# A change to a kernel

A Trainium2 kernel in Tile. Each change is traced through the code before it is run; then its result is given, and at the end why.

## The inputs

From the reference program:

~~~python
D_MODEL = 1024
BATCH = 1
SEQ = 512
DEPTH = 2
GRID_W = 64
CTX_LEN = 256
N_BRANCH = 4
MIX_W = D_MODEL // 2
HEAD_DIM = 64
S5_GROUP_CH = 16
S5_GROUPS = MIX_W // S5_GROUP_CH
S5_STATE = 64
S5_DT_MIN = 1e-3
S5_DT_MAX = 1e-1
CONV_W = 3
NA_HEADS = MIX_W // HEAD_DIM
NA_ROWS = 8
NA_COLS = 16
GQA_Q_HEADS = MIX_W // HEAD_DIM
GQA_KV_HEADS = 2
GQA_KV_W = GQA_KV_HEADS * HEAD_DIM
ATTN_BLOCK = 128
WINDOW = 128
ROPE_BASE = 10000.0
ROPE_PAIRS = HEAD_DIM // 4
EPS = 1e-6
NEG_INF = -1e30
BRANCH_NAMES = ("s5", "conv", "na", "gqa")
PROJ_LAYOUT = (
    ("s5_u", MIX_W), ("s5_gate", MIX_W),
    ("conv_v", MIX_W), ("conv_b", MIX_W), ("conv_c", MIX_W), ("conv_gate", MIX_W),
    ("na_q", MIX_W), ("na_k", MIX_W), ("na_v", MIX_W), ("na_gate", MIX_W),
    ("gqa_q", MIX_W), ("gqa_k", GQA_KV_W), ("gqa_v", GQA_KV_W), ("gqa_gate", MIX_W),
    ("merge_s5", D_MODEL), ("merge_conv", D_MODEL), ("merge_na", D_MODEL), ("merge_gqa", D_MODEL),
)
~~~

The reference program's inputs, by name, type and shape:

~~~text
x: float32 [1, 512, 1024]
c: float32 [1, 1024]
ctx: float32 [1, 256, 1024]
c_ctx: float32 [1024]
norm_g: float32 [2, 1024]
w_ada: float32 [2, 1024, 3072]
b_ada: float32 [2, 3072]
w_in: float32 [2, 1024, 10496]
s5_a_re: float32 [2, 2, 32, 64]
s5_a_im: float32 [2, 2, 32, 64]
s5_log_dt: float32 [2, 2, 32]
s5_b_re: float32 [2, 2, 32, 64, 16]
s5_b_im: float32 [2, 2, 32, 64, 16]
s5_c_re: float32 [2, 2, 32, 16, 64]
s5_c_im: float32 [2, 2, 32, 16, 64]
s5_d: float32 [2, 32, 16]
s5_w_glu: float32 [2, 512, 512]
conv_w: float32 [2, 3, 512]
conv_b: float32 [2, 512]
na_q_g: float32 [2, 64]
na_k_g: float32 [2, 64]
na_rel_bias: float32 [2, 8, 15, 31]
gqa_q_g: float32 [2, 64]
gqa_k_g: float32 [2, 64]
gqa_sink: float32 [2, 8]
w_br: float32 [2, 4, 512, 1024]
w_out: float32 [2, 1024, 1024]
~~~

## The kernel

This version passes the check below. Parts that the changes do not touch are left out, as marked.

~~~python
# ... lines 1 to 5 stand in the diff
import concourse.tile as tile
from concourse import mybir
from concourse.bass_utils import run_bass_kernel_spmd
F32 = mybir.dt.float32
F32R = mybir.dt.float32r
AF = mybir.ActivationFunctionType
OP = mybir.AluOpType
PSUM = bass.MemoryType.PSUM
L = 2
D = 1024
SEQ = 512
CTX = 256
TOK = CTX + SEQ
NEG = -1e30
EPS = 1e-6
KD = D // 128
U_BR, U_OUT, U_GLU, N_UNITS = 82, 98, 106, 108
S5_U, S5_GATE, CV_V, CV_B, CV_C, CV_GATE = 0, 4, 8, 12, 16, 20
NA_Q, NA_K, NA_V, NA_GATE, GQ_Q, GQ_K, GQ_V, GQ_GATE, MERGE = 24, 28, 32, 36, 40, 44, 45, 46, 50
C_BADA, C_G, C_CONVB, C_CONVW, C_NAQ, C_NAK, C_GQQ, C_GQK, C_SINK, N_COLS = 0, 24, 32, 36, 48, 49, 50, 51, 52, 60
B_S5, B_CONV, B_NA, B_GQA = 0, 1, 2, 3
NA_KEYS = [(0, 2), (0, 3), (1, 4), (2, 4)]
Q = 8
NCH = TOK // Q
CC = CTX // Q
SG = 4
TWO_PI_4 = [1.5703125, 0.00048375129699707031, 7.5495336018e-08]
def layouts(x, c, ctx, c_ctx, norm_g, w_ada, b_ada, w_in, s5_a_re, s5_a_im, s5_log_dt,
# ... lines 34 to 37 left out
    xc = np.concatenate([ctx[0], x[0]], axis=0)
# ... lines 39 to 41 left out
    cols = np.zeros((L, 128, N_COLS), f)
# ... lines 43 to 46 left out
    for n, g in ((C_NAQ, na_q_g), (C_NAK, na_k_g), (C_GQQ, gqa_q_g), (C_GQK, gqa_k_g)):
        cols[:, :, n] = np.tile(g, (1, 2))
# ... lines 49 to 52 left out
    br = w_br.reshape(L, 4, 4, 128, 8, 128).transpose(0, 1, 4, 3, 2, 5)
    wu[:, 82:98] = br.reshape(L, 16, 2, 128, 4, 128).transpose(0, 1, 3, 2, 4, 5).reshape(L, 16, 128, 8, 128)
    wu[:, 98:106] = w_out.reshape(L, KD, 128, 8, 128).transpose(0, 3, 2, 1, 4)
    gl = s5_w_glu.reshape(L, 4, 128, 4, 128).transpose(0, 3, 2, 1, 4)
    wu[:, 106:108] = gl.reshape(L, 2, 2, 128, 4, 128).transpose(0, 1, 3, 2, 4, 5).reshape(L, 2, 128, 8, 128)
    a["wu"] = wu.reshape(L, N_UNITS, 128, D)
    sp = np.empty((L, 128, 3, 2, 32), f)
    for n, p in enumerate((s5_a_re, s5_a_im)):
        sp[:, :, n] = np.tile(p.transpose(0, 3, 1, 2), (1, 2, 1, 1))
# ... lines 62 to 73 left out
    r, cl = np.divmod(np.arange(128), 16)
    bias = np.full((L, 8, 4, 128, 384), NEG, f)
    for j, (k0, k1) in enumerate(NA_KEYS):
        qr, qc = r, j * 16 + cl
        kr = np.concatenate([r for _ in range(k0, k1)])
        kc = np.concatenate([b * 16 + cl for b in range(k0, k1)])
# ... lines 80 to 94 left out
    above = np.where(j <= i, f(0), f(NEG))
# ... lines 96 to 100 left out
    cos, sin = np.cos(ang).astype(f).T, np.sin(ang).astype(f).T
    k[:, 1285:1797] = np.tile(cos, (4, 1))
    k[:, 1797:2309] = np.concatenate([-sin, sin, -sin, sin], axis=0)
    a["kc"] = k
    return a
class Net:
    def __init__(self, tc, nc, ap, ctx, dbg):
        self.tc, self.nc, self.ap, self.dbg = tc, nc, ap, dbg
# ... lines 109 to 125 stand in the diff
    def t3(self, pool, name, tag=None, bufs=None, dt=F32):
        return pool.tile([128, TOK], dt, name=name, tag=tag or name, bufs=bufs)
    def unit(self, l, i):
        nc, p = self.nc, self.perm
        with self.tc.high_priority():
            raw = p.tile([128, D], F32, name="wraw", bufs=2)
            nc.sync.dma_start(raw, self.ap["wu"][l, i])
            hi = p.tile([128, D], F32R, name="whi", bufs=2)
            lo = p.tile([128, D], F32R, name="wlo", bufs=2)
            nc.scalar.copy(hi, raw)
            self.lo_eng.tensor_tensor(lo, raw, hi.bitcast(F32), op=OP.subtract)
        return hi, lo
# ... lines 138 to 141 left out
    def dense(self, w, k0, nk, xh, xl, parts):
        nc = self.nc
        out = {}
        for q in parts:
            s = slice(CTX, TOK) if q == "l" else slice(0, CTX)
            o = self.ps.tile([128, 512], F32, name="p" + q, bufs=2 if q == "l" else 1)
            out[q] = o[:, :s.stop - s.start]
            n = 0
            for k in range(nk):
                c = slice((k0 + k) * 128, (k0 + k + 1) * 128)
                for a, b in ((w[0], xh), (w[0], xl), (w[1], xh)):
                    nc.tensor.matmul(out[q], a[:, c], b[k][:, s], start=n == 0, stop=n == 3 * nk - 1)
                    n += 1
        return out
    def proj(self, l, i, parts):
        return self.dense(self.unit(l, i), 0, KD, self.hh, self.hl, parts)
    @staticmethod
    def span(parts):
        return slice(0 if "c" in parts else CTX, TOK if "l" in parts else CTX)
    @staticmethod
    def sl(q):
        return slice(CTX, TOK) if q == "l" else slice(0, CTX)
# ... lines 164 to 171 stand in the diff
            nc.sync.dma_start(cv, self.ap["cv"].rearrange("a b -> () a b").to_broadcast([128, 2, D]))
            nc.scalar.activation(sc, cv, AF.Tanh, scale=0.5)
            nc.vector.scalar_tensor_tensor(sc.rearrange("p a b -> p (a b)"), sc.rearrange("p a b -> p (a b)"), 1.0,
                                           cv.rearrange("p a b -> p (a b)"), op0=OP.add, op1=OP.mult)
            nc.vector.tensor_scalar(sc, sc, 0.5, None, op0=OP.mult)
        self.siluc = sc
    def adaln(self, l, pool, blocks, vecs):
        nc = self.nc
        if l not in self.mod:
            self.mod[l] = self.perm.tile([128, 24, 2], F32, name=f"mod{l}")
        m = self.mod[l]
        for b in blocks:
            w = pool.tile([128, D], F32, name="wada", bufs=2)
            nc.sync.dma_start(w, self.ap["wada"][l, b])
            for v in vecs:
                j = pool.tile([128, D], F32, name="wadaj", bufs=1)
                nc.vector.scalar_tensor_tensor(j, w, 1.0, self.siluc[:, v], op0=OP.mult, op1=OP.mult,
                                               accum_out=m[:, b, v:v + 1])
        s = slice(blocks[0], blocks[-1] + 1)
        badd = self.cols[:, l, C_BADA + s.start:C_BADA + s.stop]
        for v in vecs:
            nc.vector.tensor_tensor(m[:, s, v], m[:, s, v], badd, op=OP.add)
            if s.start == 8:
                nc.vector.scalar_tensor_tensor(m[:, s, v], m[:, s, v], 1.0, self.cols[:, l, C_G:C_G + 8],
                                               op0=OP.add, op1=OP.mult)
            if s.start == 16:
                nc.vector.tensor_scalar(m[:, s, v], m[:, s, v], 0.25, None, op0=OP.mult)
    def norm(self, l, pool, xs, q):
        nc = self.nc
        n = self.sl(q).stop - self.sl(q).start
        nb = n // 128
        v = 0 if q == "l" else 1
        sums = self.ps.tile([128, 512], F32, name="M")
        for k in range(KD):
            sq = pool.tile([128, 512], F32, name="nsq", bufs=2)[:, :n]
            nc.scalar.activation(sq, xs[k], AF.Square)
            if k == 0:
                keep = []
            keep.append(sq)
            for b in range(nb):
                nc.tensor.matmul(sums[:, b * 8 + k:b * 8 + k + 1], sq[:, b * 128:(b + 1) * 128], self.ones[:, 0:1],
                                 start=True, stop=True)
        t = pool.tile([128, 8], F32, name="ntiny", bufs=4)
        nc.vector.tensor_reduce(t[:, :nb], sums[:, :8 * nb].rearrange("p (b k) -> p b k", k=8),
                                axis=mybir.AxisListType.X, op=OP.add)
        nc.vector.tensor_scalar(t[:, :nb], t[:, :nb], 1.0 / D, EPS, op0=OP.mult, op1=OP.add)
        r = pool.tile([128, 8], F32, name="ntiny", bufs=4)
        nc.gpsimd.tensor_tensor(r[:, :nb], t[:, :nb], self.mhalf.to_broadcast([128, nb]), op=OP.pow)
        rb = self.ps.tile([128, 512], F32, name="T", bufs=2)
        for b in range(nb):
            nc.tensor.transpose(rb[:, b * 128:(b + 1) * 128], r[:, b:b + 1].to_broadcast([128, 128]), self.ident)
        rs = pool.tile([128, 512], F32, name="nrs", bufs=1)[:, :n]
        nc.scalar.copy(rs, rb[:, :n])
        m = self.mod[l]
        s = self.sl(q)
        for k in range(KD):
            h = pool.tile([128, 512], F32, name="nh", bufs=3)[:, :n]
            nc.gpsimd.tensor_tensor(h, xs[k], rs, op=OP.mult)
            nc.vector.tensor_scalar(h, h, m[:, 8 + k, v:v + 1], m[:, k, v:v + 1], op0=OP.mult, op1=OP.add)
            self.split(self.hh[k][:, s], self.hl[k][:, s], h)
    def new_h(self):
# ... lines 233 to 243 stand in the diff
        if scale == 1.0:
# ... lines 245 to 281 stand in the diff
            d = dst[:, self.sl(q)]
            if q == "l" and na:
                nc.scalar.copy(d.rearrange("p (b r c) -> p r b c", b=4, r=8),
                               z[q].rearrange("p (r b c) -> p r b c", r=8, b=4))
            else:
                nc.scalar.copy(d, z[q])
    def qk_unit(self, l, pool, blk, gain, parts, na, scale, stacks):
        nc = self.nc
        sp = self.span(parts)
# ... lines 291 to 299 stand in the diff
            c = (b0 + b) * 128
            nc.tensor.matmul(sums[:, 2 * b:2 * b + 2], sq[:, c:c + 128], self.blk1, start=True, stop=True)
        t = pool.tile([128, 12], F32, name="qtiny", bufs=4)
        s2 = 1.0 / (scale * scale)
# ... lines 304 to 313 stand in the diff
            rb = self.ps.tile([128, 512], F32, name="T", bufs=2)
            for b in range(s.start // 128, s.stop // 128):
                nc.tensor.transpose(rb[:, b * 128 - s.start:b * 128 - s.start + 128],
# ... lines 317 to 323 stand in the diff
            nc.gpsimd.tensor_tensor(n[:, s], n[:, s], self.cos, op=OP.mult)
            nc.gpsimd.tensor_tensor(sw[:, s], sw[:, s], self.sin, op=OP.mult)
            nc.vector.tensor_tensor(n[:, s], n[:, s], sw[:, s], op=OP.add)
        hi, lo = self.t3(pool, "qhi", bufs=1, dt=F32R), self.t3(pool, "qlo", bufs=1, dt=F32R)
        self.split(hi[:, sp], lo[:, sp], n[:, sp])
        for dst, part, src, h in stacks:
            s = (hi if src == "h" else lo)[h * 64:(h + 1) * 64, sp]
            nc.sync.dma_start(dst[part * 64:(part + 1) * 64, sp].bitcast(F32), s.bitcast(F32))
    def k_stacks(self, pool):
        kh = [self.t3(pool, f"kh{h}", bufs=1, dt=F32R) for h in range(2)]
        kl = [self.t3(pool, f"kl{h}", bufs=1, dt=F32R) for h in range(2)]
        return kh, kl, [(d[h], a, s, h) for d, s in ((kh, "h"), (kl, "l")) for h in range(2) for a in range(2)]
# ... lines 336 to 355 stand in the diff
        S = self.ps.tile([128, 1024], F32, name="S")
        qa = qs[:, qtok:qtok + 128]
        for i, k in enumerate((kh, kl)):
            if n:
                nc.tensor.matmul(S[:, 512 - n:512], qa, k[:, CTX + k0 * 128:CTX + k1 * 128], start=i == 0, stop=i == 1)
        for i, k in enumerate((kh, kl)):
            nc.tensor.matmul(S[:, 512:768], qa, k[:, :CTX], start=i == 0, stop=i == 1)
# ... lines 363 to 365 left out
        nc.vector.tensor_tensor_reduce(s[:, a:640], S[:, 512 - n:768], bias, 1.0, -3.0e38, op0=OP.add, op1=OP.max,
                                       accum_out=tn[:, 0:1])
        e = 640
        if sink is not None:
            nc.gpsimd.tensor_copy(s[:, 640:641], sink)
            nc.vector.tensor_scalar(tn[:, 1:2], tn[:, 0:1], sink, -1.0, op0=OP.max, op1=OP.mult)
# ... lines 372 to 374 left out
        nc.scalar.activation(s[:, a:e], s[:, a:e], AF.Exp, bias=tn[:, 1:2], accum_out=tn[:, 2:3])
# ... lines 376 to 379 left out
        nb = (k1 - k0) + 2
        for b0 in range(0, nb, 4):
            b1 = min(nb, b0 + 4)
            T = self.ps.tile([128, 512], F32, name="T", bufs=2)
            for b in range(b0, b1):
                nc.tensor.transpose(T[:, (b - b0) * 128:(b - b0 + 1) * 128], s[:, a + b * 128:a + (b + 1) * 128], self.ident)
            c = slice(b0 * 128, b1 * 128)
            self.split(ph[:, c], pl[:, c], T[:, :(b1 - b0) * 128])
        o = self.ps.tile([128, 512], F32, name="M")
        i = 0
        for b in range(nb):
# ... lines 391 to 398 stand in the diff
        part = y[h * 64:(h + 1) * 64]
        def f(o):
            if j < 0:
                nc.scalar.copy(part[:, (j + 2) * 128:(j + 3) * 128], o)
            elif na:
                nc.scalar.copy(part[:, CTX:].rearrange("p (r b c) -> p b r c", r=8, b=4)[:, j],
                               o.rearrange("p (r c) -> p r c", c=16))
# ... lines 406 to 465 stand in the diff
        n = 2 * ng
        raw = pool.tile([128, 3, 2, ng], F32, name="sraw", bufs=1)
        for d in range(2):
            nc.sync.dma_start(raw[:, :, d], self.ap["s5p"][l][:, :, d, g0:g0 + ng])
        flat = lambda i: raw[:, i].rearrange("p d g -> p (d g)")
        are, aim, ldt = flat(0), flat(1), flat(2)
# ... lines 472 to 478 left out
        def tt(a, b, op, out=None, e=None):
            o = T() if out is None else out
# ... lines 481 to 512 left out
        sq = tt(ts(aq, -1.0, 2.0, OP.mult, OP.add), q, OP.mult, out=T(keep="sq"))
        sn = tt(tt(s0, cq, OP.mult), tt(c0, sq, OP.mult), OP.add, out=T(keep="sn"))
        cs = tt(tt(c0, cq, OP.mult), tt(s0, sq, OP.mult), OP.subtract, out=T(keep="cs"))
        P = {}
# ... lines 517 to 519 left out
        tt(mag, cs, OP.mult, out=pr[:, 1])
        tt(mag, sn, OP.mult, out=pi[:, 1])
# ... lines 522 to 565 left out
        powers(ar_, ai_, 1, 11)
        for t_ in (bi_, ai_):
            f = t_.rearrange("p a b -> p (a b)")
            V.tensor_scalar(f, f, self.sigma, None, op0=OP.mult)
        rho = mag
# ... lines 571 to 587 stand in the diff
        ng = P["ng"]
        c0 = g0 - P["g0"]
        m, gm = divmod(g0, 8)
        W = SG * NCH
        T3 = lambda: self.t3(pool, "s5", tag="s5", bufs=self.ns5)
        u = T3()
        uf = u[:, :W].rearrange("p (g c) -> p g c", g=SG)
        ub = u[:, W:].rearrange("p (g c) -> p g c", g=SG)
        for g in range(SG):
            r0 = (gm + g) * 16
            nc.sync.dma_start(uf[:, g], ud[m, r0:r0 + 16].rearrange("i (s c) -> s i c", s=Q))
        V.tensor_copy(ub[:, :, :CC], uf[:, :, :CC][:, :, ::-1])
        V.tensor_copy(ub[:, :, CC:], uf[:, :, CC:][:, :, ::-1])
        mt = pool.tile([128, 4, 2, SG, 16], F32, name="smt", bufs=1)
        for d in range(2):
            nc.sync.dma_start(mt[:, :, d], self.ap["s5m"][l][:, :, d, g0:g0 + SG])
        dd = pool.tile([16, SG, 16], F32, name="sdd", bufs=1)
# ... lines 605 to 659 left out
        C, S = T3(), T3()
        t1 = T3()
        v4 = lambda t: t.rearrange("p (e a b) -> p e a b", e=2 * SG, a=12)
        for d in range(2):
            cs = slice(d * ng + c0, d * ng + c0 + SG)
            half = lambda t: v4(t)[:, d * SG:(d + 1) * SG]
            A = lambda t: t[:, 0:12, cs].rearrange("p a e -> p e a")[:, :, :, None].to_broadcast([128, SG, 12, 8])
# ... lines 667 to 684 left out
        xs = T3()
# ... lines 686 to 688 left out
        G.tensor_tensor(xs, xs, S, op=OP.mult)
        V.tensor_tensor(x, x, xs, op=OP.add)
        gt = T3()
        V.tensor_tensor_scan(gt, R, x, 0.0, op0=OP.mult, op1=OP.add)
# ... lines 693 to 695 left out
        V.tensor_tensor(gt, gt, C, op=OP.mult)
        G.tensor_tensor(gs, gs, S, op=OP.mult)
        H = T3()
        hv, av, bv = (t.rearrange("p (d g c) -> p d g c", d=2, g=SG) for t in (H, gt, gs))
        G.memset(hv[:, 0, :, 0:1], 0.0)
        G.memset(hv[:, 1, :, CC - 1:CC], 0.0)
        V.tensor_tensor(hv[:, 0, :, 1:], av[:, 0, :, :NCH - 1], bv[:, 0, :, :NCH - 1], op=OP.subtract)
        V.tensor_tensor(hv[:, 1, :, :CC - 1], av[:, 1, :, :CC - 1][:, :, ::-1], bv[:, 1, :, :CC - 1][:, :, ::-1],
                        op=OP.subtract)
        V.tensor_tensor(hv[:, 1, :, CC:], av[:, 1, :, CC - 1:NCH - 1][:, :, ::-1], bv[:, 1, :, CC - 1:NCH - 1][:, :, ::-1],
                        op=OP.subtract)
        a = CC if l == L - 1 else 0
        o = self.ps.tile([128, 512], F32, name="T", bufs=2)
        for g in range(SG):
            og = o[:, g * NCH + a:(g + 1) * NCH]
            nc.tensor.matmul(og, TT[:, g], uf[:, g, a:], start=True, stop=False)
            nc.tensor.matmul(og, WO[:, 0, g, 1:9].rearrange("p k i -> p (k i)"), hv[:, 0, g, a:], start=False, stop=False)
            nc.tensor.matmul(og, WO[:, 1, g, 0:8].rearrange("p k i -> p (k i)"), hv[:, 1, g, a:], start=False, stop=True)
        yo = T3()
# ... lines 715 to 733 stand in the diff
                yv = y.rearrange("p (t c) -> p t c", t=Q)
                for g in range(8):
                    nc.sync.dma_start(yv[g * 16:(g + 1) * 16, :, a:],
                                      yd[m, :, g].rearrange("(t o) c -> o t c", o=16)[:, :, a:])
                q = self.t3(pool, "s5", tag="s5", bufs=self.ns5)
                qv = q.rearrange("p (t c) -> p t c", t=Q)
# ... lines 740 to 753 stand in the diff
        for i in range(2):
            w = self.unit(l, U_GLU + i)
# ... lines 756 to 791 stand in the diff
        sp = self.span(parts)
        ah = [self.t3(pool, f"ah{k}", dt=F32R) for k in range(KD)]
        al = [self.t3(pool, f"al{k}", dt=F32R) for k in range(KD)]
        for k in range(KD):
            self.split(ah[k][:, sp], al[k][:, sp], acc[k][:, sp])
        for m in range(8):
            x = xnew(m)
            nc.sync.dma_start(x[:, sp], xold(m)[:, sp])
            z = self.dense(self.unit(l, U_OUT + m), 0, KD, ah, al, parts)
            for q in parts:
                nc.vector.scalar_tensor_tensor(x[:, self.sl(q)], z[q], self.mod[l][:, 16 + m, (0 if q == "l" else 1):(1 if q == "l" else 2)],
                                               x[:, self.sl(q)], op0=OP.mult, op1=OP.add)
def body(tc, nc, ap, dbg=()):
    with ExitStack() as ctx:
        net = Net(tc, nc, ap, ctx, dbg)
# ... lines 807 to 839 stand in the diff
                if l < L - 1:
                    for m in range(8):
                        nc.sync.dma_start(xd[m], xn[m])
                        net.dump(f"x{l}{m}", xn[m])
                    with tc.tile_pool(name=f"nm_{l}", bufs=1) as p:
                        for q in "cl":
                            net.norm(l + 1, p, [x[:, net.sl(q)] for x in xn], q)
                else:
                    for m in range(8):
                        nc.sync.dma_start(ap["out"][m], xn[m][:, CTX:])
def build(arrays, dbg=()):
    nc = bacc.Bacc("TRN2", target_bir_lowering=False, num_devices=1)
    ap = {n: nc.dram_tensor(n, a.shape, F32, kind="ExternalInput").ap() for n, a in arrays.items()}
    ap["out"] = nc.dram_tensor("out", (KD, 128, SEQ), F32, kind="ExternalOutput").ap()
    for n in dbg:
        ap[n] = nc.dram_tensor(n, (128, TOK), F32, kind="ExternalOutput").ap()
# ... lines 856 to 866 left out
~~~

## The check

Each version is built for the chip and then run in the instruction-level simulator with its race detector on. The run must end, and the outputs must be finite and agree with the reference within bounds. A version can fail by a data race, a semaphore race, a deadlock, NaN or inf, wrong values, a read of memory that it has not written, or a refusal by the build. The simulator fills memory that was never written with NaN and refuses most reads of bytes that still belong to an earlier tile. Tile gives a tile its slot at its first write; tiles of one tag take their slots in the order in which the code first writes them, while other ready work may be reordered; a deadlock over slots is found when the kernel is built.

## Change 1, to the kernel above

~~~diff
--- before.py
+++ after.py
@@ -1,5 +1,5 @@
 import math
-from contextlib import ExitStack
+from contextlib import ExitStack, nullcontext
 import numpy as np
 import concourse.bacc as bacc
 import concourse.bass as bass
@@ -109,17 +109,19 @@
         pool = lambda name, **k: ctx.enter_context(tc.tile_pool(name=name, bufs=1, **k))
         self.perm = pool("perm")
         self.ps = pool("ps", space=PSUM)
-        nc_ = self.perm.tile([128, 2309], F32, name="kc")
-        nc.sync.dma_start(nc_, ap["kc"])
-        k = nc_
+        k = self.perm.tile([128, 133], F32, name="kc")
+        nc.sync.dma_start(k, ap["kc"][:, :133])
         self.sigma, self.mhalf, self.econst = k[:, 0:1], k[:, 1:2], k[:, 2:3]
         self.blk1, self.ident = k[:, 3:5], k[:, 5:133]
-        self.gmask, self.gmask3, self.zeros = k[:, 133:773], k[:, 773:1285], k[:, 901:1157]
-        self.cos, self.sin = k[:, 1285:1797], k[:, 1797:2309]
         self.cols = self.perm.tile([128, L, N_COLS], F32, name="cols")
         nc.sync.dma_start(self.cols, ap["cols"].rearrange("l p n -> p l n"))
         self.mod = {}
         self.gd = {}
+    def attention_constants(self, pool):
+        k = pool.tile([128, 2176], F32, name="kb")
+        self.nc.sync.dma_start(k, self.ap["kc"][:, 133:])
+        self.gmask, self.gmask3, self.zeros = k[:, 0:640], k[:, 640:1152], k[:, 768:1024]
+        self.cos, self.sin = k[:, 1152:1664], k[:, 1664:2176]
     def dump(self, name, t):
         if name in self.dbg:
             self.nc.sync.dma_start(self.ap[name], t)
@@ -164,8 +166,8 @@
     def split(self, hi, lo, src, e=None):
         self.nc.scalar.copy(hi, src)
         (e or self.nc.vector).tensor_tensor(lo, src, hi.bitcast(F32), op=OP.subtract)
-    def silu_c(self):
-        nc, p = self.nc, self.perm
+    def silu_c(self, p):
+        nc = self.nc
         sc = p.tile([128, 2, D], F32, name="siluc")
         with self.tc.tile_pool(name="sc", bufs=1) as q:
             cv = q.tile([128, 2, D], F32, name="cvb")
@@ -233,11 +235,12 @@
         p = self.perm
         self.hh = [self.t3(p, f"hh{k}", dt=F32R) for k in range(KD)]
         self.hl = [self.t3(p, f"hl{k}", dt=F32R) for k in range(KD)]
-    def gate(self, l, i, br, m, y, parts, scale=1.0, order="r"):
-        nc, p = self.nc, self.perm
+    def gate(self, l, pool, i, br, m, y, parts, scale=1.0, tags=(("gt", 2), ("ghi", 1), ("glo", 1))):
+        nc, p = self.nc, pool
         sp = self.span(parts)
         z = self.proj(l, i, parts)
-        t = self.t3(p, "gt", bufs=2)
+        (n0, b0), (n1, b1), (n2, b2) = tags
+        t = self.t3(p, n0, bufs=b0)
         for q in parts:
             nc.scalar.activation(t[:, self.sl(q)], z[q], AF.Tanh, scale=0.5)
             nc.vector.scalar_tensor_tensor(t[:, self.sl(q)], t[:, self.sl(q)], 1.0, z[q], op0=OP.add, op1=OP.mult)
@@ -245,37 +248,40 @@
             nc.gpsimd.tensor_tensor(t[:, sp], t[:, sp], y[:, sp], op=OP.mult)
         else:
             nc.vector.scalar_tensor_tensor(t[:, sp], t[:, sp], scale, y[:, sp], op0=OP.mult, op1=OP.mult)
-        hi, lo = self.t3(p, "ghi", bufs=1, dt=F32R), self.t3(p, "glo", bufs=1, dt=F32R)
+        hi, lo = self.t3(p, n1, bufs=b1, dt=F32R), self.t3(p, n2, bufs=b2, dt=F32R)
         self.split(hi[:, sp], lo[:, sp], t[:, sp])
         if (l, br) not in self.gd:
             self.gd[l, br] = self.tc.dram_tile([4, 2, 128, TOK], F32, name=f"gd{l}{br}")
         g = self.gd[l, br]
         nc.sync.dma_start(g[m, 0][:, sp], hi[:, sp].bitcast(F32))
         nc.sync.dma_start(g[m, 1][:, sp], lo[:, sp].bitcast(F32))
-    def conv(self, l, pool, parts):
+    def conv(self, l, pool, parts, m):
         nc = self.nc
         sp = self.span(parts)
-        for m in range(4):
-            z = self.proj(l, CV_V + m, parts)
-            v = self.t3(pool, "cvv", bufs=1)
-            for q in parts:
-                nc.scalar.copy(v[:, self.sl(q)], z[q])
-            z = self.proj(l, CV_C + m, parts)
-            for q in parts:
-                nc.vector.tensor_tensor(v[:, self.sl(q)], z[q], v[:, self.sl(q)], op=OP.mult)
-            y = self.t3(pool, "cvy", bufs=1)
-            w = lambda t: self.cols[:, l, C_CONVW + 4 * t + m:C_CONVW + 4 * t + m + 1]
-            nc.vector.tensor_scalar(y[:, sp], v[:, sp], w(1), self.cols[:, l, C_CONVB + m:C_CONVB + m + 1],
-                                    op0=OP.mult, op1=OP.add)
-            for q in parts:
-                s = self.sl(q)
-                a, b = slice(s.start, s.stop - 1), slice(s.start + 1, s.stop)
-                nc.vector.scalar_tensor_tensor(y[:, b], v[:, a], w(0), y[:, b], op0=OP.mult, op1=OP.add)
-                nc.vector.scalar_tensor_tensor(y[:, a], v[:, b], w(2), y[:, a], op0=OP.mult, op1=OP.add)
-            z = self.proj(l, CV_B + m, parts)
-            for q in parts:
-                nc.vector.tensor_tensor(y[:, self.sl(q)], z[q], y[:, self.sl(q)], op=OP.mult)
-            self.gate(l, CV_GATE + m, B_CONV, m, y, parts)
+        z = self.proj(l, CV_V + m, parts)
+        v = self.t3(pool, "cvv", bufs=1)
+        for q in parts:
+            nc.scalar.copy(v[:, self.sl(q)], z[q])
+        yield
+        z = self.proj(l, CV_C + m, parts)
+        for q in parts:
+            nc.vector.tensor_tensor(v[:, self.sl(q)], z[q], v[:, self.sl(q)], op=OP.mult)
+        y = self.t3(pool, "cvy", bufs=1)
+        w = lambda t: self.cols[:, l, C_CONVW + 4 * t + m:C_CONVW + 4 * t + m + 1]
+        nc.vector.tensor_scalar(y[:, sp], v[:, sp], w(1), self.cols[:, l, C_CONVB + m:C_CONVB + m + 1],
+                                op0=OP.mult, op1=OP.add)
+        for q in parts:
+            s = self.sl(q)
+            a, b = slice(s.start, s.stop - 1), slice(s.start + 1, s.stop)
+            nc.vector.scalar_tensor_tensor(y[:, b], v[:, a], w(0), y[:, b], op0=OP.mult, op1=OP.add)
+            nc.vector.scalar_tensor_tensor(y[:, a], v[:, b], w(2), y[:, a], op0=OP.mult, op1=OP.add)
+        yield
+        z = self.proj(l, CV_B + m, parts)
+        for q in parts:
+            nc.vector.tensor_tensor(y[:, self.sl(q)], z[q], y[:, self.sl(q)], op=OP.mult)
+        yield
+        self.gate(l, pool, CV_GATE + m, B_CONV, m, y, parts)
+        yield
     def evac(self, dst, z, parts, na):
         nc = self.nc
         for q in parts:
@@ -291,9 +297,9 @@
         b0 = sp.start // 128
         nb = 6 - b0
         z = self.proj(l, blk, parts)
-        raw = self.t3(pool, "qraw", tag="qt", bufs=5)
+        raw = self.t3(pool, "qraw", tag="qt", bufs=4)
         self.evac(raw, z, parts, na)
-        sq = self.t3(pool, "qsq", tag="qt", bufs=5)
+        sq = self.t3(pool, "qsq", tag="qt", bufs=4)
         nc.gpsimd.tensor_tensor(sq[:, sp], raw[:, sp], raw[:, sp], op=OP.mult)
         sums = self.ps.tile([128, 512], F32, name="M")
         for b in range(nb):
@@ -304,10 +310,10 @@
         nc.vector.tensor_scalar(t[:, :2 * nb], sums[:, :2 * nb], s2 / 64, EPS * s2, op0=OP.mult, op1=OP.add)
         r = pool.tile([128, 12], F32, name="qtiny", bufs=4)
         nc.gpsimd.tensor_tensor(r[:, :2 * nb], t[:, :2 * nb], self.mhalf.to_broadcast([128, 2 * nb]), op=OP.pow)
-        rw = self.t3(pool, "qrw", tag="qt", bufs=5)
+        rw = self.t3(pool, "qrw", tag="qt", bufs=4)
         nc.gpsimd.tensor_copy(rw[:, :nb * 128].rearrange("p (b c) -> p b c", c=64),
                               r[:, :2 * nb][:, :, None].to_broadcast([128, 2 * nb, 64]))
-        n = self.t3(pool, "qn", tag="qt", bufs=5)
+        n = self.t3(pool, "qn", tag="qt", bufs=4)
         g = self.cols[:, l, gain:gain + 1]
         for q in parts:
             s = self.sl(q)
@@ -317,7 +323,7 @@
                                     rw[:, (b - b0) * 128:(b - b0 + 1) * 128], self.ident)
             nc.vector.scalar_tensor_tensor(n[:, s], raw[:, s], g, rb[:, :s.stop - s.start], op0=OP.mult, op1=OP.mult)
         if not na:
-            sw = self.t3(pool, "qsw", tag="qt", bufs=5)
+            sw = self.t3(pool, "qsw", tag="qt", bufs=4)
             s = self.sl("l")
             for a, b in ((0, 32), (32, 0), (64, 96), (96, 64)):
                 nc.sync.dma_start(sw[a:a + 32, s], n[b:b + 32, s])
@@ -336,20 +342,23 @@
     def q_stacks(self, pool):
         qs = [self.t3(pool, f"qs{h}", bufs=1, dt=F32R) for h in range(2)]
         return qs, [(qs[h], a, s, h) for h in range(2) for a, s in ((0, "h"), (1, "l"))]
-    def v_unit(self, l, pool, blk, na):
-        nc = self.nc
+    def v_proj(self, l, pool, blk, na, A):
         z = self.proj(l, blk, "cl")
-        raw = self.t3(pool, "vraw", tag="qt", bufs=5)
+        A["vraw"] = raw = self.t3(pool, "vraw", bufs=1)
         self.evac(raw, z, "cl", na)
+    def v_turn(self, pool, A):
+        nc = self.nc
+        raw = A["vraw"]
         vh = pool.tile([128, 6, 128], F32R, name="vh", bufs=1)
         vl = pool.tile([128, 6, 128], F32R, name="vl", bufs=1)
         for b0, b1 in ((0, 2), (2, 6)):
             o = self.ps.tile([128, 512], F32, name="T", bufs=2)
-            for b in range(b0, b1):
-                nc.tensor.transpose(o[:, (b - b0) * 128:(b - b0 + 1) * 128], raw[:, b * 128:(b + 1) * 128], self.ident)
+            with self.tc.issue_after(self.last_pv) if self.last_pv is not None else nullcontext():
+                for b in range(b0, b1):
+                    nc.tensor.transpose(o[:, (b - b0) * 128:(b - b0 + 1) * 128], raw[:, b * 128:(b + 1) * 128], self.ident)
             n = (b1 - b0) * 128
             self.split(vh[:, b0:b1].rearrange("p b c -> p (b c)"), vl[:, b0:b1].rearrange("p b c -> p (b c)"), o[:, :n])
-        return vh, vl
+        A["vh"], A["vl"] = vh, vl
     def attend(self, pool, qs, kh, kl, vh, vl, vc, qtok, k0, k1, bias, sink, dst):
         nc = self.nc
         n = (k1 - k0) * 128
@@ -391,8 +400,9 @@
             vb = 2 + k0 + b if b < k1 - k0 else b - (k1 - k0)
             c = slice(b * 128, (b + 1) * 128)
             for v, p in ((vh, ph), (vh, pl), (vl, ph)):
-                nc.tensor.matmul(o[:64, :128], v[:, vb, vc:vc + 64], p[:, c], start=i == 0, stop=i == 3 * nb - 1)
+                last = nc.tensor.matmul(o[:64, :128], v[:, vb, vc:vc + 64], p[:, c], start=i == 0, stop=i == 3 * nb - 1)
                 i += 1
+        self.last_pv = last.ins
         dst(o[:64, :128])
     def store_y(self, y, h, j, na):
         nc = self.nc
@@ -406,60 +416,116 @@
             else:
                 nc.scalar.copy(part[:, CTX + j * 128:CTX + (j + 1) * 128], o)
         return f
-    def na(self, l, pool, parts):
-        nc = self.nc
+    def na_setup(self, pool):
+        self.biases, self.nbias = [], 0
         for i in range(3):
-            b = pool.tile([128, 640], F32, name=f"bias{i}", bufs=1)
-            nc.gpsimd.memset(b[:, 384:], 0.0)
-            if i == 0:
-                biases = []
-            biases.append(b)
-        nbias = 0
-        for m in range(4):
-            kh, kl, ks = self.k_stacks(pool)
-            self.qk_unit(l, pool, NA_K + m, C_NAK, "cl", True, 1.0, ks)
-            vh, vl = self.v_unit(l, pool, NA_V + m, True)
-            qs, qst = self.q_stacks(pool)
-            self.qk_unit(l, pool, NA_Q + m, C_NAQ, parts, True, 0.125, qst)
-            y = self.t3(pool, "y", bufs=2)
-            for h in range(2):
-                for j in range(4):
-                    b = biases[nbias % 3]
-                    nbias += 1
-                    k0, k1 = NA_KEYS[j]
-                    a = 384 - (k1 - k0) * 128
-                    nc.sync.dma_start(b[:, a:384], self.ap["bias"][l, 2 * m + h, j][:, a:])
-                    self.attend(pool, qs[h], kh[h], kl[h], vh, vl, h * 64, CTX + j * 128, k0, k1, b[:, a:],
-                                None, self.store_y(y, h, j, True))
-                if "c" in parts:
-                    for j in (-2, -1):
-                        self.attend(pool, qs[h], kh[h], kl[h], vh, vl, h * 64, (j + 2) * 128, 0, 0, self.zeros,
-                                    None, self.store_y(y, h, j, True))
-            self.dump(f"yna{l}{m}", y)
-            self.gate(l, NA_GATE + m, B_NA, m, y, parts)
-    def gqa(self, l, pool, parts):
-        nc = self.nc
-        kh, kl, ks = self.k_stacks(pool)
+            b = pool.tile([128, 640], F32, name=f"bias{i}")
+            self.nc.gpsimd.memset(b[:, 384:], 0.0)
+            self.biases.append(b)
+    def na_k(self, l, pool, m, A):
+        A["kh"], A["kl"], ks = self.k_stacks(pool)
+        self.qk_unit(l, pool, NA_K + m, C_NAK, "cl", True, 1.0, ks)
+    def na_q(self, l, pool, m, parts, A):
+        A["qs"], qst = self.q_stacks(pool)
+        self.qk_unit(l, pool, NA_Q + m, C_NAQ, parts, True, 0.125, qst)
+    def na_tiles(self, l, pool, m, parts, A):
+        nc = self.nc
+        A["y"] = y = self.t3(pool, "y", bufs=2)
+        for h in range(2):
+            args = (pool, A["qs"][h], A["kh"][h], A["kl"][h], A["vh"], A["vl"], h * 64)
+            for j in range(4):
+                b = self.biases[self.nbias % 3]
+                self.nbias += 1
+                k0, k1 = NA_KEYS[j]
+                a = 384 - (k1 - k0) * 128
+                nc.sync.dma_start(b[:, a:384], self.ap["bias"][l, 2 * m + h, j][:, a:])
+                self.attend(*args, CTX + j * 128, k0, k1, b[:, a:], None, self.store_y(y, h, j, True))
+                yield
+            if "c" in parts:
+                for j in (-2, -1):
+                    self.attend(*args, (j + 2) * 128, 0, 0, self.zeros, None, self.store_y(y, h, j, True))
+                    yield
+        self.dump(f"yna{l}{m}", y)
+    def gqa_kv(self, l, pool, A):
+        A["kh"], A["kl"], ks = self.k_stacks(pool)
         self.qk_unit(l, pool, GQ_K, C_GQK, "cl", False, 1.0, ks)
-        vh, vl = self.v_unit(l, pool, GQ_V, False)
-        for m in range(4):
-            qs, qst = self.q_stacks(pool)
-            self.qk_unit(l, pool, GQ_Q + m, C_GQQ, parts, False, 0.125, qst)
-            y = self.t3(pool, "y", bufs=2)
-            kv = m // 2
-            for h in range(2):
-                sink = self.cols[:, l, C_SINK + 2 * m + h:C_SINK + 2 * m + h + 1]
-                for j in range(4):
-                    k0, k1 = max(0, j - 1), min(4, j + 2)
-                    mask = self.gmask3 if j == 3 else self.gmask[:, 128 if j == 0 else 0:]
-                    self.attend(pool, qs[h], kh[kv], kl[kv], vh, vl, kv * 64, CTX + j * 128, k0, k1, mask, sink,
-                                self.store_y(y, h, j, False))
-                if "c" in parts:
-                    for j in (-2, -1):
-                        self.attend(pool, qs[h], kh[kv], kl[kv], vh, vl, kv * 64, (j + 2) * 128, 0, 0, self.zeros,
-                                    sink, self.store_y(y, h, j, False))
-            self.dump(f"ygq{l}{m}", y)
-            self.gate(l, GQ_GATE + m, B_GQA, m, y, parts)
+        yield
+        self.v_proj(l, pool, GQ_V, False, A)
+        yield
+    def gqa_q(self, l, pool, m, parts, A):
+        A["qs"], qst = self.q_stacks(pool)
+        self.qk_unit(l, pool, GQ_Q + m, C_GQQ, parts, False, 0.125, qst)
+    def gqa_tiles(self, l, pool, m, parts, A):
+        A["y"] = y = self.t3(pool, "y", bufs=2)
+        kv = m // 2
+        for h in range(2):
+            sink = self.cols[:, l, C_SINK + 2 * m + h:C_SINK + 2 * m + h + 1]
+            args = (pool, A["qs"][h], A["kh"][kv], A["kl"][kv], A["vh"], A["vl"], kv * 64)
+            for j in range(4):
+                k0, k1 = max(0, j - 1), min(4, j + 2)
+                mask = self.gmask3 if j == 3 else self.gmask[:, 128 if j == 0 else 0:]
+                self.attend(*args, CTX + j * 128, k0, k1, mask, sink, self.store_y(y, h, j, False))
+                yield
+            if "c" in parts:
+                for j in (-2, -1):
+                    self.attend(*args, (j + 2) * 128, 0, 0, self.zeros, sink, self.store_y(y, h, j, False))
+                    yield
+        self.dump(f"ygq{l}{m}", y)
+    def front(self, l, pool, parts):
+        self.attention_constants(pool)
+        self.na_setup(pool)
+        self.last_pv = None
+        A = [{} for _ in range(8)]
+        def one(f, *a):
+            f(*a)
+            yield
+        def gate(m):
+            i, br = (NA_GATE, B_NA) if m < 4 else (GQ_GATE, B_GQA)
+            return one(lambda: self.gate(l, pool, i + m % 4, br, m % 4, A[m]["y"], parts))
+        def qkv(m):
+            yield from one(self.na_k, l, pool, m, A[m])
+            yield from one(self.v_proj, l, pool, NA_V + m, True, A[m])
+            yield from one(self.na_q, l, pool, m, parts, A[m])
+        def gq(m):
+            if m == 0:
+                yield from self.gqa_kv(l, pool, A[4])
+            else:
+                for n in ("kh", "kl"):
+                    A[4 + m][n] = A[4][n]
+            yield from one(self.gqa_q, l, pool, m, parts, A[4 + m])
+        conv = lambda m: self.conv(l, pool, parts, m)
+        su = lambda m: one(self.s5_u, l, pool, m)
+        for _ in qkv(0):
+            pass
+        dense = [[qkv(1), conv(0)], [qkv(2), conv(1)], [qkv(3), gate(0)], [gq(0), gate(1), su(0)], [gq(1), gate(2), conv(2)],
+                 [gq(2), gate(3), conv(3)], [gq(3), gate(4), su(1)], [gate(5), su(2), su(3), gate(6)]]
+        for m in range(8):
+            if m <= 4:
+                self.v_turn(pool, A[m])
+            else:
+                A[m]["vh"], A[m]["vl"] = A[4]["vh"], A[4]["vl"]
+            tiles = self.na_tiles(l, pool, m, parts, A[m]) if m < 4 else self.gqa_tiles(l, pool, m - 4, parts, A[m])
+            nt = 2 * (4 + 2 * ("c" in parts))
+            units = [u for g in dense[m] for u in [g]]
+            self.weave(tiles, nt, units, self.units_in[m])
+        for _ in gate(7):
+            pass
+    units_in = [7, 7, 4, 5, 6, 6, 3, 4]
+    @staticmethod
+    def weave(a, na, gens, nb):
+        def chain():
+            for g in gens:
+                yield from g
+        b = chain()
+        done = 0
+        for i in range(na):
+            next(a, None)
+            while done < nb * (i + 1) // na:
+                next(b, None)
+                done += 1
+        for g in (a, b):
+            for _ in g:
+                pass
     def s5_prep(self, l, pool, g0, ng):
         nc = self.nc
         V, G = nc.vector, nc.gpsimd
@@ -571,17 +637,16 @@
         for st in range(3):
             rho = tt(rho, rho, OP.mult, out=T(keep=f"rho{st}"))
         return dict(pr=pr, pi=pi, fr=fr, fi=fi, br=br_, bi=bi_, ar=ar_, ai=ai_, rho=rho, g0=g0, ng=ng)
-    def s5_u(self, l, pool):
-        nc = self.nc
-        d = self.tc.dram_tile([4, 128, TOK], F32, name=f"ud{l}")
-        for m in range(4):
-            z = self.proj(l, S5_U + m, "cl")
-            u = self.t3(pool, "s5", tag="s5", bufs=self.ns5)
-            uv = u.rearrange("p (s c) -> p s c", s=Q)
-            nc.scalar.copy(uv[:, :, :CC], z["c"].rearrange("p (c s) -> p s c", s=Q))
-            nc.scalar.copy(uv[:, :, CC:], z["l"].rearrange("p (c s) -> p s c", s=Q))
-            nc.sync.dma_start(d[m], u)
-        return d
+    def s5_u(self, l, pool, m):
+        nc = self.nc
+        if m == 0:
+            self.ud = self.tc.dram_tile([4, 128, TOK], F32, name=f"ud{l}")
+        z = self.proj(l, S5_U + m, "cl")
+        u = self.t3(pool, "u", bufs=1)
+        uv = u.rearrange("p (s c) -> p s c", s=Q)
+        nc.scalar.copy(uv[:, :, :CC], z["c"].rearrange("p (c s) -> p s c", s=Q))
+        nc.scalar.copy(uv[:, :, CC:], z["l"].rearrange("p (c s) -> p s c", s=Q))
+        nc.sync.dma_start(self.ud[m], u)
     def s5_half(self, l, pool, P, g0, ud, yd):
         nc = self.nc
         V, G = nc.vector, nc.gpsimd
@@ -715,19 +780,17 @@
         yv = yo[:, :W].rearrange("p (g c) -> p g c", g=SG)[:, :, a:]
         nc.scalar.copy(yv, o[:, :W].rearrange("p (g c) -> p g c", g=SG)[:, :, a:])
         nc.sync.dma_start(yd[m, :, gm:gm + SG, a:], yv)
-    def s5(self, l, pool, parts):
-        nc = self.nc
-        sp = self.span(parts)
-        self.ns5 = 12
-        ud = self.s5_u(l, pool)
+    def s5_steps(self, l, pool, parts):
+        nc = self.nc
+        self.ns5 = 8
         yd = self.tc.dram_tile([4, 128, 8, NCH], F32, name=f"yd{l}")
-        g2, gh, gl = [], [], []
+        self.g2 = []
         a = CC if l == L - 1 else 0
-        PG = 16
+        PG = 8
         for g0 in range(0, 32, SG):
             if g0 % PG == 0:
                 P = self.s5_prep(l, pool, g0, PG)
-            self.s5_half(l, pool, P, g0, ud, yd)
+            self.s5_half(l, pool, P, g0, self.ud, yd)
             if g0 % 8 == 8 - SG:
                 m = g0 // 8
                 y = self.t3(pool, "s5", tag="s5", bufs=self.ns5)
@@ -740,14 +803,19 @@
                 self.dump(f"ys5{l}{m}", y)
                 va = lambda t: t[:, :, a:]
                 nc.scalar.activation(va(qv), va(yv), AF.Square)
-                nc.gpsimd.tensor_scalar(va(qv), va(qv), 0.044715, 1.0, op0=OP.mult, op1=OP.add)
-                nc.gpsimd.tensor_tensor(va(qv), va(qv), va(yv), op=OP.mult)
+                nc.vector.tensor_scalar(va(qv), va(qv), 0.044715, 1.0, op0=OP.mult, op1=OP.add)
+                nc.vector.tensor_tensor(va(qv), va(qv), va(yv), op=OP.mult)
                 nc.scalar.activation(va(qv), va(qv), AF.Tanh, scale=math.sqrt(2 / math.pi))
                 g = self.t3(pool, f"g2{m}")
                 nc.vector.scalar_tensor_tensor(g.rearrange("p (c t) -> p t c", t=Q)[:, :, a:], va(qv), 1.0, va(yv),
                                                op0=OP.add, op1=OP.mult)
-                g2.append(g)
-        for g in g2:
+                self.g2.append(g)
+            yield
+    def s5_glu(self, l, pool, parts):
+        nc = self.nc
+        sp = self.span(parts)
+        gh, gl = [], []
+        for g in self.g2:
             h_, l_ = (self.t3(pool, "s5", tag="s5", bufs=self.ns5, dt=F32R) for n in "hl")
             self.split(h_[:, sp], l_[:, sp], g[:, sp])
             gh.append(h_), gl.append(l_)
@@ -756,36 +824,51 @@
             for j in range(2):
                 m = 2 * i + j
                 z = self.dense(w, 4 * j, 4, gh, gl, parts)
-                t = self.t3(pool, "s5", tag="s5", bufs=self.ns5)
+                t = self.t3(pool, "mt", bufs=3)
                 for q in parts:
                     nc.scalar.activation(t[:, self.sl(q)], z[q], AF.Tanh, scale=0.25)
-                nc.vector.scalar_tensor_tensor(t[:, sp], t[:, sp], 1.0, g2[m][:, sp], op0=OP.add, op1=OP.mult)
-                self.dump(f"yglu{l}{m}", t)
-                self.gate(l, S5_GATE + m, B_S5, m, t, parts, scale=0.25)
-    def back(self, l, pa, pool, parts):
+                nc.vector.scalar_tensor_tensor(self.g2[m][:, sp], t[:, sp], 1.0, self.g2[m][:, sp], op0=OP.add, op1=OP.mult)
+                self.dump(f"yglu{l}{m}", self.g2[m])
+    def s5_gates(self, l, pool, parts):
+        for m in range(4):
+            self.gate(l, pool, S5_GATE + m, B_S5, m, self.g2[m], parts, scale=0.25,
+                      tags=(("mt", 3), ("s5", self.ns5), ("s5", self.ns5)))
+    def merge(self, l, pool, br, parts, acc):
         nc = self.nc
         sp = self.span(parts)
-        acc = [self.t3(pa, f"acc{k}") for k in range(KD)]
-        for n, br in enumerate((B_CONV, B_NA, B_GQA, B_S5)):
-            gh, gl = [], []
-            for m in range(4):
-                for lst, i, nm in ((gh, 0, "gh"), (gl, 1, "gl")):
-                    t = self.t3(pool, f"{nm}{m}", dt=F32R, bufs=1)
-                    nc.sync.dma_start(t[:, sp].bitcast(F32), self.gd[l, br][m, i][:, sp])
-                    lst.append(t)
-            for m in range(8):
-                z = self.proj(l, MERGE + br * 8 + m, parts)
-                t = self.t3(pool, "mt", bufs=3)
-                for q in parts:
-                    nc.scalar.activation(t[:, self.sl(q)], z[q], AF.Tanh, scale=0.5)
-                if m % 2 == 0:
-                    w = self.unit(l, U_BR + br * 4 + m // 2)
-                b = self.dense(w, 4 * (m % 2), 4, gh, gl, parts)
-                dst = acc[m] if n == 0 else t
-                for q in parts:
-                    nc.vector.scalar_tensor_tensor(dst[:, self.sl(q)], t[:, self.sl(q)], 1.0, b[q], op0=OP.add, op1=OP.mult)
-                if n:
-                    nc.gpsimd.tensor_tensor(acc[m][:, sp], acc[m][:, sp], t[:, sp], op=OP.add)
+        first = not acc
+        gh, gl = [], []
+        for m in range(4):
+            for lst, i, nm in ((gh, 0, "gh"), (gl, 1, "gl")):
+                t = self.t3(pool, f"{nm}{m}", dt=F32R, bufs=1)
+                nc.sync.dma_start(t[:, sp].bitcast(F32), self.gd[l, br][m, i][:, sp])
+                lst.append(t)
+        for m in range(8):
+            z = self.proj(l, MERGE + br * 8 + m, parts)
+            t = self.t3(pool, "mt", bufs=3)
+            for q in parts:
+                nc.scalar.activation(t[:, self.sl(q)], z[q], AF.Tanh, scale=0.5)
+            if m % 2 == 0:
+                w = self.unit(l, U_BR + br * 4 + m // 2)
+            b = self.dense(w, 4 * (m % 2), 4, gh, gl, parts)
+            if first:
+                acc.append(self.t3(self.pacc, f"acc{m}"))
+            dst = acc[m] if first else t
+            for q in parts:
+                nc.vector.scalar_tensor_tensor(dst[:, self.sl(q)], t[:, self.sl(q)], 1.0, b[q], op0=OP.add, op1=OP.mult)
+            if not first:
+                nc.gpsimd.tensor_tensor(acc[m][:, sp], acc[m][:, sp], t[:, sp], op=OP.add)
+            yield
+    def back(self, l, pool, parts):
+        acc = []
+        def merges():
+            for br in (B_CONV, B_NA, B_GQA):
+                yield from self.merge(l, pool, br, parts, acc)
+        self.weave(self.s5_steps(l, pool, parts), 32 // SG, [merges()], 24)
+        self.s5_glu(l, pool, parts)
+        self.s5_gates(l, pool, parts)
+        for _ in self.merge(l, pool, B_S5, parts, acc):
+            pass
         return acc
     def final(self, l, pool, acc, parts, xold, xnew):
         nc = self.nc
@@ -807,33 +890,34 @@
         net.ones = net.perm.tile([128, 1], F32, name="ones")
         nc.vector.memset(net.ones, 1.0)
         net.new_h()
-        net.silu_c()
         xd = tc.dram_tile([KD, 128, TOK], F32, name="xd")
-        with tc.tile_pool(name="pro", bufs=1) as p:
-            xs = [net.t3(p, f"x{k}") for k in range(KD)]
-            for k in range(KD):
-                nc.sync.dma_start(xs[k], ap["xc"][:, k])
-            for v, q in ((0, "l"), (1, "c")):
-                net.adaln(0, p, range(0, 8), (v,))
-                net.adaln(0, p, range(8, 16), (v,))
-                net.norm(0, p, [x[:, net.sl(q)] for x in xs], q)
         for l in range(L):
             parts = "cl" if l < L - 1 else "l"
-            with tc.tile_pool(name=f"s5_{l}", bufs=1) as p:
-                net.s5(l, p, parts)
-                net.conv(l, p, parts)
+            with ExitStack() as c1:
+                if l == 0:
+                    ps_ = c1.enter_context(tc.tile_pool(name="silu", bufs=1))
+                    net.silu_c(ps_)
+                    with tc.tile_pool(name="pro", bufs=1) as p:
+                        xs = [net.t3(p, f"x{k}") for k in range(KD)]
+                        for k in range(KD):
+                            nc.sync.dma_start(xs[k], ap["xc"][:, k])
+                        for v, q in ((0, "l"), (1, "c")):
+                            net.adaln(0, p, range(0, 8), (v,))
+                            net.adaln(0, p, range(8, 16), (v,))
+                            net.norm(0, p, [x[:, net.sl(q)] for x in xs], q)
+                p = c1.enter_context(tc.tile_pool(name=f"at_{l}", bufs=1))
+                net.front(l, p, parts)
                 if l == 0:
                     net.adaln(0, p, range(16, 24), (0, 1))
-            with tc.tile_pool(name=f"at_{l}", bufs=1) as p:
-                net.na(l, p, parts)
-                net.gqa(l, p, parts)
-                if l == 0:
                     for b in range(0, 24, 8):
                         net.adaln(1, p, range(b, b + 8), (0, 1) if b < 16 else (0,))
-            with tc.tile_pool(name=f"ac_{l}", bufs=1) as pa:
+            with ExitStack() as stack:
+                pa = stack.enter_context(tc.tile_pool(name=f"ac_{l}", bufs=1))
+                net.pacc = pa
                 with tc.tile_pool(name=f"bk_{l}", bufs=1) as p:
-                    acc = net.back(l, pa, p, parts)
-                xn = [net.t3(pa, f"xn{m}") for m in range(8)]
+                    acc = net.back(l, p, parts)
+                px = stack.enter_context(tc.tile_pool(name=f"xn_{l}", bufs=1))
+                xn = [net.t3(px, f"xn{m}") for m in range(8)]
                 with tc.tile_pool(name=f"fin_{l}", bufs=1) as p:
                     net.final(l, p, acc, parts, (lambda m: ap["xc"][:, m]) if l == 0 else (lambda m: xd[m]),
                               lambda m: xn[m])
~~~

### Trace

1. Hunks in order.
- `__init__`: `kc` shrinks to 133 columns. Masks, `cos` and `sin` move to tile `kb` (2176 columns) in the attention pool.
- `silu_c` takes a pool; `gate` takes a pool and tags; `conv` becomes a generator per `m`.
- `qk_unit`: tag `qt` goes from 5 to 4 slots.
- `v_unit` splits into `v_proj` (tag `vraw`, 1 slot) and `v_turn` (`vh`, `vl`, `issue_after`). `attend` records `last_pv`.
- `na` and `gqa` split into generators; `front` and `weave` interleave them with dense units.
- `s5_u` runs per `m` with tag `u` and sets `self.ud`.
- `s5_steps`: `ns5` 12 to 8, `PG` 16 to 8, two GpSimd ops move to VectorE.
- `s5_glu` writes `g2` in place; `s5_gates` uses tags `mt` and `s5`.
- `merge` and `back` interleave S5 steps with merges.
- `body`: pools `silu`, `pro`, `at`, `ac`, `bk`, `xn`, `fin` are nested anew.

2. Constants. 2309 − 133 = 2176. The old offsets 133, 773, 901, 1157, 1285 and 1797 less 133 give 0, 640, 768, 1024, 1152 and 1664, which match `kb`. `attention_constants` is the first call in `front`, ahead of every use. `siluc` is read by `adaln` only for `l == 0`, inside `c1`, where pool `silu` is open.

3. Tag `qt` with 4 slots. A GQA unit writes `raw`, `sq`, `rw`, `n`, `sw` in that order. Does the fifth wait for ever? `sw` is first written by the DMA from `n`, which follows the ops that write `n` from `raw` and `rb`. By then `sq` has been read by the `sums` matmuls, so a slot can be freed without `sw`. This closes.

4. `weave` in `front`, layer 0: `nt` = 2·(4+2) = 12. For m = 0, `units_in[0]` = 7 and `dense[0]` = `[qkv(1), conv(0)]`, which yields 3 + 4 = 7.
- i = 0: tile (h0, j0); 7·1//12 = 0, no unit.
- i = 1: tile (h0, j1); 7·2//12 = 1, so `na_k(m=1)` is traced.
- i = 2 to 11: ten more tiles of block 0 follow.
- i = 3 adds `v_proj(1)` (28//12 = 2); i = 5 adds `na_q(1)` (42//12 = 3).

5. `na_k(1)` calls `k_stacks`, unchanged: `self.t3(pool, f"kh{h}", bufs=1, dt=F32R)`, with `tag=tag or name`. The new `kh0`, `kh1`, `kl0`, `kl1` share one slot each with those of block 0. Their first writes are the `dma_start(dst[...])` lines at the end of `qk_unit`. The slot is released only after every accessor of the old tile, and block 0 reads `A["kh"][1]` up to tile i = 11. The data stays right because `args` holds the old tile objects. The question is whether anything in tiles 2 to 11 waits on the blocked DMAs.

6. What the blocked DMAs hold. They read `qhi` and `qlo` (1 slot each), so those slots stay taken until tile 11 has issued its score matmuls.
- `na_q(1)` needs `qhi` for its `split`, so it waits and holds `n`, one `qt` slot.
- Its earlier stages use PSUM tags `pl`, `pc`, `M` and `T`, which `attend` partly shares. `sums` (`M`) is released by the `tensor_scalar` into `qtiny`; `rb` (`T`) by the op that writes `n`.
- Those stages write four `qt` tiles. The `n` of `na_k(1)` is freed by its `split` into `qhi`, which block 0's q unit released long before. All four slots can be had, so `M` and `T` pass on to later tiles.
- `conv(0)` uses `cvv`, `cvy`, `gt`, `ghi`, `glo`, and needs nothing blocked.

With ready work reordered, block 0 finishes and the DMAs proceed.

7. `vraw` for block 1 waits for `v_turn(0)`, traced before the weave. `v_turn(1)` is traced after `weave` drains, so its `T` tiles come after the last tile of block 0. `vl` is released by the last PV matmul, the one `issue_after` names, and `vh` by the one before it. No cycle forms. Rounds m = 1 and 2 repeat the pattern with one blocked q unit, followed by `conv(1)` or `gate(0)`.

8. Tag `y`, 2 slots. `gate(0)` is traced in round m = 2, while `y0`, `y1` are live and `y2` needs a slot.
- `units_in[2]` = 4, so units come at i = 2, 5, 8, 11: `na_k(3)`, `v_proj(3)`, `na_q(3)`, `gate(0)`.
- `y2` is first written by `store_y` of tile i = 0, `nc.scalar.copy(part..., o)`. It needs `y0`'s slot, released only by `gate(0)`. Until then `o` (tag `M`, pool default `bufs=1`) is held.

9. Can `gate(0)` run first? Its `proj` uses `whi`, `wlo` and `pl`, `pc`, first written in code order after the projections of `na_k(3)`, `v_proj(3)` and `na_q(3)`. `pc` has `bufs=1`, so each earlier `pc` must be evacuated first.
- `na_k(3)` evacuates into `raw` (`qt`). Block 2's q unit has freed its slots once block 1 ended, so this succeeds. It then writes `sq`.
- Its `sums` is an `M` tile traced after the `o` of tiles 0 to 2, so it waits behind tile 0's held `o`. `raw` and `sq` hold 2 of 4 `qt` slots. `rw` is first written from `r`, which needs `sums`.
- `v_proj(3)` evacuates into `vraw`, freed by `v_turn(2)`.
- `na_q(3)` evacuates into its own `raw`. Two slots are free, but tiles of one tag are first written in code order, and `rw` and `n` of `na_k(3)` precede it. This `raw` cannot be written.

10. The cycle, from steps 8 and 9:
- The `pc` of `na_q(3)` is never released, so the `pc` matmuls of `gate(0)` cannot start.
- `gate(0)` never reads `y0`, so `y2` gets no slot and tile 0's `o` keeps `M`.
- `sums` of `na_k(3)` waits for `M`, `rw` waits for `sums`, and `raw` of `na_q(3)` waits for `rw`.

Every link stands in printed lines, and it holds on every schedule.

11. Remaining places, briefly.
- `dense[6]` yields 3 and `dense[7]` 4, as `units_in` says; `ud` is made by `su(0)` first.
- `s5_glu` holds 8 `s5` tiles in 8 slots, and its `t` moved to `mt`. The `s5` tiles of `s5_gates` wait only for the GLU matmuls.
- The number of live `T3()` tiles in `s5_half` against 8 slots, and the dependence of `s5_prep` on `PG`, lie in lines left out.
- The SBUF total of `at_0` cannot be formed, since some `attend` allocations are left out.

12. Weighing. The slot cycle through `y`, `M`, `qt` and `pc` in round m = 2 of layer 0 is certain by the printed lines and is found at build, before any simulated access. A refusal for space in `at_0` is possible but cannot be shown, and ranks second. The build should report a deadlock.

Verdict before the run: it deadlocks (chance of passing: 6 in 100).

### Result

The version deadlocked.

~~~text
DeadlockException: Deadlock detected!
Tile y_2589 (needed by I-2625, InstTensorCopy from kernel.py::414) is waiting for a slot of tag 'y' (without tag= or offset=, a tile's tag is its name) of pool 'at_0' (bufs=2); all of that tag's slots are held by y_1654, y_718.
Tile M_2652 (needed by I-2653, InstMatmult from kernel.py::403) is waiting for a slot of tag 'M' (without tag= or offset=, a tile's tag is its name) of pool 'ps' (bufs=1); all of that tag's slots are held by M_2612.
Tile S_2995 (needed by I-2996, InstMatmult from kernel.py::369) is waiting for a slot of tag 'S' (without tag= or offset=, a tile's tag is its name) of pool 'ps' (bufs=1); all of that tag's slots are held by S_2959.
Tile s_2964 (needed by I-2966, InstCustomDveAnt from kernel.py::375) is waiting for a slot of tag 's' (without tag= or offset=, a tile's tag is its name) of pool 'at_0' (bufs=3); all of that tag's slots are held by s_2819, s_2852, s_2877.
Tile pc_3267 (needed by I-3268, InstMatmult from kernel.py::155) is waiting for a slot of tag 'pc' (without tag= or offset=, a tile's tag is its name) of pool 'ps' (bufs=1); all of that tag's slots are held by pc_3088.
Tile whi_3639 (needed by I-3641, InstTensorCopy from kernel.py::137) is waiting for a slot of tag 'whi' (without tag= or offset=, a tile's tag is its name) of pool 'perm' (bufs=2); all of that tag's slots are held by whi_3263, whi_3473.
Tile wraw_3982 (needed by I-3983, InstDMACopy from kernel.py::134) is waiting for a slot of tag 'wraw' (without tag= or offset=, a tile's tag is its name) of pool 'perm' (bufs=2); all of that tag's slots are held by wraw_3637, wraw_3802.
If the tiles on a line above must be live at the same time, raise bufs= for their tag or give some of them another tag.
  line 947, in kernel: nc = build(a)
  line 940, in build: with tile.TileContext(nc) as tc:
~~~

## Trying a fix

Steps 8 to 10 found it. y_2589 is `y2`, with y_718 and y_1654 holding both slots; pc_3267 is `gate(0)`'s, behind `na_q(3)`'s pc_3088. The gate must precede units needing `M`, at no space cost; `dense[3]` slips alike, and `dense[4]` to `dense[6]` get the same order.

~~~diff
--- before.py
+++ after.py
@@ -498,6 +498,6 @@
         for _ in qkv(0):
             pass
-        dense = [[qkv(1), conv(0)], [qkv(2), conv(1)], [qkv(3), gate(0)], [gq(0), gate(1), su(0)], [gq(1), gate(2), conv(2)],
-                 [gq(2), gate(3), conv(3)], [gq(3), gate(4), su(1)], [gate(5), su(2), su(3), gate(6)]]
+        dense = [[qkv(1), conv(0)], [qkv(2), conv(1)], [gate(0), qkv(3)], [gate(1), gq(0), su(0)], [gate(2), gq(1), conv(2)],
+                 [gate(3), gq(2), conv(3)], [gate(4), gq(3), su(1)], [gate(5), su(2), su(3), gate(6)]]
         for m in range(8):
             if m <= 4:
~~~

Each gate now comes first in its round and needs only projection tiles and its own `gt`, `ghi` and `glo`, none of which waits for `M`. It reads the finished older `y` and frees the slot that the new block wants. Unit counts and space stay as they were. The risk is a second fault hidden by the first: the `s5` tag with 8 slots in `s5_half`, resting on left-out lines. Passing is more likely than not. Chance of passing: 71 in 100.

The patched version passed the check.

The pass confirms that tracing `gate(0)` ahead of `qkv(3)` frees the `y` slot. It also shows that the feared `s5` and `at_0` limits hold, in the check alone, since no chip ran it. This cures the fault. "Each gate now comes first in its round" is false for `gate(6)`, last in `dense[7]`, and `gate(7)`, after the rounds. Only one unit preceded the gates in `dense[4]` to `dense[6]`, so that order may be more than needed, and no run tested it or `dense[3]` alone. The interleaving stays, but a new block's first `store_y` still waits for a gate traced after it.

## Why change 1 failed

The check's rule decides: tiles of one tag are first written in code order, so a gate cannot overtake earlier units on `pc`, whatever else is reordered. The original kernel had `bufs=2` for `y` as well, but `na` and `gqa` called `gate` right after each block's tiles, so the older `y` had its last reader traced before the next block began.

On a chip. The build stops while the instructions are being ordered, so no program exists and nothing reaches a chip.

The trace in hindsight. Steps 8, 9 and 10 decided it and hold. The patched version keeps `ns5` = 8, `PG` = 8 and the pool contents and passes. This settles step 11's doubts on `s5_half` slots, `s5_prep` and space in `at_0`, which rested on left-out lines.

To carry over. When a change interleaves stages and delays the last reader of a tile, count the live tiles of its tag against `bufs` at the next first write. Then check whether that reader sits, in the code order of any tag that it shares with other work, behind work that waits on that write.
